# A change to a kernel

A Trainium2 kernel in raw Bass. Each change is traced through the code before it is run; then its result is given, and at the end why.

## The inputs

From the reference program:

~~~python
D_MODEL = 1024
BATCH = 1
SEQ = 512
DEPTH = 2
N_MIXERS = 2
N_HGRN_LAYERS = (DEPTH + 1) // 2
N_ATTN_LAYERS = DEPTH // 2
HGRN_EXPAND = 128
HGRN_HEADS = D_MODEL // HGRN_EXPAND
HGRN_KEY_DIM = HGRN_EXPAND
HGRN_VAL_DIM = D_MODEL // HGRN_HEADS
HGRN_QK_WIDTH = HGRN_HEADS * HGRN_KEY_DIM
HGRN_V_WIDTH = HGRN_HEADS * HGRN_VAL_DIM
HGRN_IN_WIDTH = 2 * HGRN_QK_WIDTH + 2 * HGRN_V_WIDTH
HGRN_CHUNK = 64
ATTN_HEAD_DIM = 128
DILATED_GROUPS = ((128, 1), (512, 4), (2048, 16))
HEADS_PER_GROUP = 4
N_GROUPS = len(DILATED_GROUPS)
ATTN_HEADS = HEADS_PER_GROUP * N_GROUPS
ATTN_WIDTH = ATTN_HEADS * ATTN_HEAD_DIM
ROPE_THETA = 10000.0
D_FF = ((8 * D_MODEL // 3 + 255) // 256) * 256
NORM_EPS = 1e-6
DEPTH_2 = 1
NSA_HEADS = 8
NSA_KV_GROUPS = 2
NSA_HPG = NSA_HEADS // NSA_KV_GROUPS
NSA_HEAD_DIM = 64
N_NSA_BRANCH = 3
CMP_LEN = 32
CMP_STRIDE = 16
CMP_HIDDEN = 128
SLC_LEN = 64
SLC_TOPK = 16
WINDOW = 512
Q_BLOCK = 128
FORCE_SCORE = 1.0e4
GLA_HEADS = 4
GLA_DK = 64
def setup_inputs(seed=0):
    out = dict(first_inputs(seed))
    for name, value in second_inputs(seed + 1).items():
        if name != "x":
            out[name + "_2"] = value
    return out
def setup_inputs(seed=0):
    import zlib
    import numpy as np
    out = dict(_drawn_inputs(seed))
    spreads = {}
    factors = {'hgrn_out_norm': 3.049,
     'norm_mix_2': 3.783,
     'cmp_pe_k_2': 8.0,
     'cmp_pe_v_2': 22.821,
     'gla_gate_b_2': 3.461,
     'gla_norm_2': 7.57,
     'norm_ffn_2': 12.243}
    for name, (base, spread) in spreads.items():
        noise = np.random.default_rng([zlib.crc32(name.encode()), seed]).standard_normal(out[name].shape)
        drawn = base * np.exp(spread * noise) if base else spread * noise
        out[name] = jnp.asarray(drawn.astype(out[name].dtype))
    for name, factor in factors.items():
        out[name] = (out[name] * factor).astype(out[name].dtype)
    return out
~~~

## The kernel

This version passes the check below. Parts that the changes do not touch are left out, as marked.

~~~python
import concourse.bass as bass
from concourse import mybir
from contextlib import ExitStack
F32 = mybir.dt.float32
R32 = mybir.dt.float32r
U32 = mybir.dt.uint32
ALU = mybir.AluOpType
ACT = mybir.ActivationFunctionType
AX = mybir.AxisListType
P = 128
T = 512
D = 1024
DC = D // P
# ... lines 14 to 16 left out
HEADS_H = 8
C = 128
NCH = T // C
LEVELS = 7
NORMS = 8
GROUPS = 3
HPG = 4
# ... lines 24 to 26 left out
HD = 64
NB = 32
# ... lines 29 to 35 left out
HC = FC // 2
# ... lines 37 to 57 left out
SPLIT = [(name, k) for name, units, _ in SECTIONS for k in range(units) if (name, k) not in PLAIN]
SPLIT_AT = {unit: n for n, unit in enumerate(SPLIT)}
def split_use(section, k, i=None, per=0):
    n = SPLIT_AT[(section, k)]
    done = n + 1 if i is None else i * per + (n + 1)
    if n < 2:
        return n % 2, done, None
    last, lk = SPLIT[n - 2]
    free = FIRST[last] + lk + 1
    return n % 2, done, free if i is None else i * per + free
def two_later(section, k):
    return SPLIT[SPLIT_AT[(section, k)] + 2]
def ring_use(section, k, i=None, per=0):
    n = FIRST[section] + k
    count = 16 * (n // RING + 1)
    return n % RING, count if i is None else i * (16 * per // RING) + count
def program(nc, a, out):
    names = """x_loaded norm_consts consts_loaded w_hi w_lo u_tmp u_hi u_lo_even u_lo_odd g_full g_hi g_lo o_full o_hi o_lo
        m_full m_hi m_lo spilled reloaded nsa_consts w_used h_ready sq_ready sq_sum ms_ready rstd lb_steps
        sig_f sig_q sig_g vf_ready forget key query silu_g log_f cum dec_in dec_out chunk_decay
        x_ready vt_ps vt_ready kt_ps kt_ready score_ps scores st_ps states o_ps o_sq o_ms o_rstd o_scaled
        gate_norm up_norm gate_sig gate_silu stored credit
# ... lines 80 to 82 left out
        hid_sig hid kc_ps kc_ready vc_ps vbd cs_ps cs_masked cs_max cs_sub cs_exp cs_sum cs_rec cs_gate cs_valid cs_w
# ... lines 84 to 86 left out
    with ExitStack() as ctx:
# ... lines 88 to 97 left out
        ctx.enter_context(nc.sbuf_tensor("between", [P, (us_at - arena_at) // 4 - ARENA], F32))
        h = arena[:, H_AT:ARENA].rearrange("p (c t) -> p c t", c=DC)
        hid = nc.alloc_sbuf_tensor_at("hid", [P, 2, HC, T], R32, offset=arena_at)
# ... lines 101 to 106 left out
        ident = sb("ident_sb", P)
# ... lines 108 to 123 left out
        ps = ctx.enter_context(nc.psum_tensor("ps", [P, 8, 512], F32))
        def views(used=0):
            at = [used]
# ... lines 127 to 139 left out
        take = views(used=2 * HC * T)
        sq_, sf_, sg_ = take(T), take(T), take(T)
        vf, fg, key0, qry0, lf = take(T), take(T), take(T), take(T), take(T)
# ... lines 143 to 146 left out
        vT = take(NCH, C)
        kT = take(NCH, C)
        sc_mat = take(T)
        st = take(NCH, P)
        chd = take(NCH)
# ... lines 152 to 155 left out
        take = views(used=2 * HC * T)
# ... lines 157 to 175 left out
        gsc, gst, gosq, gors = take(T), take(NCH, P), take(T), take(T)
# ... lines 177 to 180 left out
        gchd = take(2, NCH)
# ... lines 182 to 186 left out
        take = views(used=28 * T)
# ... lines 188 to 191 left out
        take = views(used=H_AT)
# ... lines 193 to 203 left out
        take = views(used=2 * HC * T)
# ... lines 205 to 217 left out
        constants = ((gains, "gains"), (ones, "ones"), (ident, "ident"), (lvl_mask, "lvl_mask"), (reset, "reset"),
# ... lines 219 to 223 left out
        def _(sp):
            for c in range(DC):
                sp.dma_start(h[:, c], a["x"][:, c]).then_inc(s["x_loaded"], 16)
            for dst, name in constants[:2]:
                sp.dma_start(dst[:], a[name]).then_inc(s["norm_consts"], 16)
            for name, units, width in SECTIONS:
                w, n0 = a["w_" + name], FIRST[name]
                k0 = 0
                if n0 == 0:
                    for k in range(RING):
                        sp.dma_start(ring[:, k, 0:width], w[k]).then_inc(w_ready[k], 16)
                    for dst, const in constants[2:]:
                        sp.dma_start(dst[:], a[const]).then_inc(s["consts_loaded"], 16)
# ... lines 237 to 251 left out
        def cnt(head, per, n):
            return per * head + n if isinstance(head, int) else head[0] * (2 * per) + (per * head[1] + n)
        def later(head, n):
            return head + n if isinstance(head, int) else (head[0], head[1] + n)
        def hgrn_unit(head, k):
            return ("hgrn", 4 * head + k) if isinstance(head, int) else ("hgrn", 4 * head[1] + k, head[0], 8)
# ... lines 258 to 269 left out
        def _(pe):
            def plain(section, k, rhs, bank, i=None, per=0, first=True, last=True, n=8):
                r, v = ring_use(section, k, i, per)
                pe.wait_ge(w_ready[r], v)
                for c in range(n):
                    m = nc.tensor.matmul(ps[:, bank], ring[:, r, c * P:(c + 1) * P], rhs(c),
                                         start=first and c == 0, stop=last and c == n - 1)
                return m
            def unit(section, k, act, bank, i=None, per=0, n=8, ready=None, part=None):
                r, v, _ = split_use(section, k, i, per)
                lo, hi = part or (0, n)
                if lo == 0:
                    pe.wait_ge(s["w_lo"], v)
                for c in range(lo, hi):
                    if ready is not None:
                        ready(c)
                    w = slice(c * P, (c + 1) * P)
                    nc.tensor.matmul(ps[:, bank], ws[:, 0, r, w], act[:, 0, c], start=c == 0, stop=False)
                    nc.tensor.matmul(ps[:, bank], ws[:, 0, r, w], act[:, 1, c], start=False, stop=False)
                    m = nc.tensor.matmul(ps[:, bank], ws[:, 1, r, w], act[:, 0, c], start=False, stop=c == n - 1)
                return m
            THIRDS = ((0, 3), (3, 6), (6, 8))
            def used(m):
                m.then_inc(s["w_used"], 1)
            def mean_square(n):
                pe.wait_ge(s["sq_sum"], 6 * (n + 1))
                nc.tensor.matmul(ps[:, 6], ones[:], nacc, start=True, stop=False)
                pe.wait_ge(s["sq_ready"], 8 * (n + 1))
                nc.tensor.matmul(ps[:, 6], ones[:], nsq[:, 3], start=False, stop=True).then_inc(s["ms_ready"], 1)
            def u_chunk(m):
# ... lines 300 to 308 stand in the diff
                        used(unit(section, j, act, j % 2, i, RING, ready=None if j else chunk))
            def ffn(f, k_upd, m):
                for half in range(2):
                    gu, down, G = f"gu{f}{'ab'[half]}", f"down{f}{'ab'[half]}", HC * (2 * f + half)
                    def tile(j, i=None, ready=None):
                        at = G + j + 1 if i is None else i * 2 + (G + j + 1)
                        pe.wait_ge(s["g_full"], at)
                        if ready is not None:
                            pe.wait_ge(s["h_ready"], h_done(k_upd - 1, DC - 2))
                        used(unit(gu, 2 * j, us, 2 * (j % 2), i, 4, ready=ready))
                        if ready is not None:
                            mean_square((1, 3, 6)[f])
                            pe.wait_ge(s["h_ready"], h_done(k_upd - 1, DC - 1))
                        used(unit(gu, 2 * j + 1, us, 2 * (j % 2) + 1, i, 4))
                    tile(0, ready=None if half else u_chunk(m))
# ... lines 324 to 330 left out
                    with pe.Fori(0, DC // 4) as i:
                        for j in range(4):
                            pe.wait_ge(s["h_ready"], i * 4 + (8 * (k_upd + half) + j + 1))
                            used(unit(down, j, hid, 4 + j % 2, i, 4, n=HC, ready=hid_chunk if j == 0 else None))
            BANK = (1, 0, 2, 3)
            FREED = ("sig_f", "query", "silu_g", "vf_ready")
            def hgrn_project(head, k, ready=None, part=None):
                name, first, *loop = hgrn_unit(head, k)
                if head != 0 and (part is None or part[0] == 0):
                    pe.wait_ge(s[FREED[k]], cnt(later(head, -1), 1, 1))
                m = unit(name, first, us, BANK[k], *loop, ready=ready, part=part)
                if part is None or part[1] == 8:
                    used(m)
            def chunk_scores(head, it, dv, k_, q_, rows, first_x=True, between=lambda n: None):
                for c in range(NCH):
                    t = slice(c * C, (c + 1) * C)
                    m = nc.tensor.matmul(ps[:, 4, t], k_[rows, t], q_[rows, t], start=True, stop=True)
                m.then_inc(s["score_ps"], 1)
                for n, levels in enumerate(LEVEL_PAIRS, 1):
# ... lines 350 to 353 left out
                    for k, l in enumerate(levels):
                        for c in range(NCH):
                            t, at = slice(c * C, (c + 1) * C), (k * NCH + c) * C // 2
                            later_half = dv[rows, l, t].rearrange("p (b h m) -> p b h m", h=2, m=1 << l)[:, :, 1]
                            m = nc.tensor.matmul(ps[:, 4 + n % 2, at:at + C // 2], dv[rows, l, t], later_half,
                                                 start=True, stop=True)
                    m.then_inc(s["score_ps"], 1)
                    if n < len(LEVEL_PAIRS):
                        between(n - 1)
            def chunk_states(keys, values):
                for c in range(NCH - 1):
                    m = nc.tensor.matmul(ps[:, 6, c * C:(c + 1) * C], keys(c), values(c), start=True, stop=True)
                m.then_inc(s["st_ps"], 1)
            def chunk_outputs(head, it, values, sc, stv, dv, rows):
                pe.wait_ge(s["scores"], cnt(head, 8, 8))
                pe.wait_ge(s["states"], cnt(head, 3, 3))
                pe.wait_ge(s["x_ready"], cnt(it, 9, 9))
                for c in range(NCH):
                    t = slice(c * C, (c + 1) * C)
                    m = nc.tensor.matmul(ps[:, 7, t], values(c), sc[:, t], start=True, stop=c == 0)
                    if c:
                        m = nc.tensor.matmul(ps[:, 7, t], stv[rows, c], dv[rows, L_STATE, t], start=False, stop=True)
                m.then_inc(s["o_ps"], 1)
            def output_mean_square(head, sq):
# ... lines 378 to 413 stand in the diff
                hgrn_project(0, k, ready=None if k else u_chunk(0))
            for k in range(2):
# ... lines 416 to 422 stand in the diff
                    w = slice(cc * width, (cc + 1) * width)
                    uh, ul = us[:, 0, c0 + cc, toks], us[:, 1, c0 + cc, toks]
                    nc.tensor.matmul(o, uh, ws[:, 0, rr, w], start=first and cc == 0, stop=False)
                    nc.tensor.matmul(o, uh, ws[:, 1, rr, w], start=False, stop=False)
                    m = nc.tensor.matmul(o, ul, ws[:, 0, rr, w], start=False, stop=last and cc == per - 1)
                return m
            mean_square(2)
            for g in range(GROUPS):
                base = 4 * (g % 2)
                for n in range(4):
                    rr, v, _ = split_use("attn_v", 4 * g + n)
# ... lines 434 to 441 left out
                    used(m)
            def qk_tile(N):
                if N >= 4:
                    pe.wait_ge(s["rope_sin"], 2 * (N - 3))
                elif N == 0:
                    pe.wait_ge(s["av_ready"], GROUPS * TT)
                used(unit("attn_qk", N, us, N % 4))
# ... lines 449 to 467 left out
            def attn_out(k):
# ... lines 469 to 478 left out
                used(m)
            def attn_core(j):
                for n, g in enumerate((1, 2, 0)):
                    pe.wait_ge(s["p_norm"], 2 * j + 1 + (g == 0))
                    for b in range(TT):
                        for half in range(2 if g == 0 else 1):
                            m = nc.tensor.transpose(SC_BANKS[g][:, b, half * P:(half + 1) * P],
                                                    SC[g][:, b, half * P:(half + 1) * P], ident[:])
# ... lines 487 to 504 left out
            for j in range(HPG):
                N = 6 * (j + 1)
# ... lines 507 to 524 left out
            def fm_tile(n):
                if n >= 2:
                    pe.wait_ge(s["nt_ready"], n - 1)
                used(unit("gla_fm", n, us, n % 2, ready=None if n else u_chunk(4)))
            def token_major(section, units, per, width, base, freed=lambda tt: None, after=lambda n: None):
                for n in range(units):
                    rr, v, _ = split_use(section, n)
# ... lines 532 to 537 left out
                    used(m)
# ... lines 539 to 542 left out
            used(unit("gla_lr", 0, us, 0))
# ... lines 544 to 553 left out
            MID_FREED = {"kv0": ("ngate_ready", 1), "kv1": ("ngate_ready", 2), "r0": ("nt_ready", 6), "k0": ("nt_ready", 7),
                         "r1": ("gr_silu", 1), "k1": ("nt_ready", 8), "q0": ("gr_silu", 2), "q1": ("nt_ready", 9),
                         "q2": ("nt_ready", 10), "q3": ("nt_ready", 11), "r2": ("nt_ready", 12), "r3": ("nt_ready", 13)}
            def mid(name, part=None):
                if part is None or part[0] == 0:
                    sem, v = MID_FREED[name]
                    pe.wait_ge(s[sem], v)
                m = unit("mid", MID_UNIT[name], us, MID_BANK[name], part=part)
                if part is None or part[1] == 8:
                    used(m)
            ROT_AFTER = (8, 9, 10, 11, 12, 13)
            ROT_BANK = (2, 3, 4, 5, 4, 5)
            def nsa_rotate(x):
# ... lines 567 to 569 left out
                elif x >= 4:
# ... lines 571 to 573 left out
            def compress_hidden(x):
                pe.wait_ge(s["kvpe"], 8 * (x + 1))
                pe.wait_ge(s["nrope_sin"], x + 1)
                for half in range(2):
# ... lines 578 to 582 left out
                    used(m)
            def compress_out():
                pe.wait_ge(s["cmp_loaded"], 32)
                pe.wait_ge(s["hid"], 2)
# ... lines 587 to 603 left out
            def gla_scores(hh, weave):
# ... lines 605 to 607 left out
                chunk_scores(I, HEADS_H + p, gdec, kg[:, p], qg[:, p], rows, first_x=hh % 2 == 0,
                             between=lambda n: mid(weave, THIRDS[n]))
            def gla_keys(p):
                pe.wait_ge(s["o_rstd"], 2 * (HEADS_H + 2 * p) + 2)
                pe.wait_ge(s["x_ready"], 9 * (HEADS_H + p) + 8)
                for c in range(NCH - 1):
                    m = nc.tensor.transpose(ps[:, 6, c * C:(c + 1) * C], gdec[:, L_END, c * C:(c + 1) * C], ident[:])
                m.then_inc(s["kt_ps"], 1)
            def gla_states(hh):
                pe.wait_ge(s["kt_ready"], HEADS_H + hh // 2 + 1)
                pe.wait_ge(s["o_rstd"], 2 * (HEADS_H + hh) + 2)
# ... lines 619 to 659 left out
            for b in range(2):
                for k in range(4):
                    tt, g = divmod(b * 4 + k, 2)
                    m = nc.tensor.transpose(ps[:, 2 + b, k * P:(k + 1) * P],
                                            sC[:, tt, 4 * g:4 * g + 4].rearrange("p h n -> p (h n)"), ident[:])
# ... lines 665 to 688 left out
            def nsa_transposes(e):
                base = ps[:, 3 * (e % 2):3 * (e % 2) + 3].rearrange("p a n -> p (a n)")
                for tt in range(TT):
                    pe.wait_ge(s["ns_scaled"], 4 * e + tt + 1)
                    for k in range(tt + 1):
                        at = KOFF[k] + (tt - k) * P
                        m = nc.tensor.transpose(base[:, at:at + P], prob[:, e % 2, OFF[tt] + k * P:OFF[tt] + (k + 1) * P],
                                                ident[:])
# ... lines 697 to 721 left out
            for j in range(DC):
# ... lines 723 to 726 left out
                used(unit("merge", 3 * j, us, b))
                used(unit("merge", 3 * j + 1, us, b + 1))
# ... lines 729 to 737 left out
                used(m)
            project("mix_out", 7, hid, s["m_lo"])
# ... lines 740 to 742 left out
        def _(act):
            def hi(section, k, i=None, per=0):
                r, v = ring_use(section, k, i, per)
                slot, _, free = split_use(section, k, i, per)
                w = WIDTH[section]
                if free is not None:
                    act.wait_ge(s["w_used"], free)
                act.wait_ge(w_ready[r], v)
                nc.scalar.copy(ws[:, 0, slot, 0:w], ring[:, r, 0:w]).then_inc(s["w_hi"], 1)
            def norm(n, nxt=None):
                m = NORM_INPUT[n]
                for c in range(DC):
                    if n == 0:
                        act.wait_ge(s["x_loaded"], 16 * 8)
                    else:
                        act.wait_ge(s["h_ready"], h_done(NORM_AFTER[n], c))
# ... lines 759 to 761 left out
                if nxt:
                    hi(nxt, 0)
# ... lines 764 to 766 left out
                for c in range(DC):
                    if c == 4:
                        hi(nxt, 1)
                    act.wait_ge(s["u_tmp"], 8 * m + c + 1)
                    nc.scalar.copy(us[:, 0, c], utmp[:, c % 4]).then_inc(s["u_hi"], 1)
            def early_norm(n, section, nxt, weights=lambda c: None):
                m = NORM_INPUT[n]
                for c in range(DC):
                    weights(c)
                    if section and c + 2 < DC:
                        hi(section, c + 2)
                    if c == DC - 2:
                        hi(nxt, 0)
                    act.wait_ge(s["h_ready"], h_done(NORM_AFTER[n], c))
# ... lines 781 to 784 left out
                    nc.scalar.copy(us[:, 0, c], utmp[:, c % 4]).then_inc(s["u_hi"], 1)
                hi(nxt, 1)
                hi(nxt, 2)
# ... lines 788 to 793 left out
            def ffn(f, nxt):
                for half in range(2):
                    gu, down, G = f"gu{f}{'ab'[half]}", f"down{f}{'ab'[half]}", HC * (2 * f + half)
                    def tile(j, i=None):
                        x = j % 2
                        at = lambda v, per: v if i is None else i * per + v
                        last = j == HC - 1
                        if last:
                            hi(down, 0)
                        elif half or j:
# ... lines 804 to 806 left out
                        hi(down, 1) if last else hi(gu, 2 * j + 3, i, 4)
                        act.wait_ge(s["g_full"], at(G + j + 3, 2))
                        dst = hid[:, 0, j] if i is None else hid[:, 0, bass.ds(i * 2 + j, 1)].rearrange("p a t -> p (a t)")
                        nc.scalar.copy(dst, gtmp[:, x]).then_inc(s["g_hi"], 1)
# ... lines 811 to 821 left out
            def decay_exps(it, dv, part):
                lo, hi, ready = ((5, 7, 2), (3, 5, 4), (0, 3, 7), (7, 8, 8))[part]
                act.wait_ge(s["dec_in"], cnt(it, 8, ready))
                nc.scalar.activation(dv[:, lo:hi], dv[:, lo:hi], ACT.Exp).then_inc(s["dec_out"], 1)
            def state_exps(it, cum, dv, ends):
# ... lines 827 to 829 left out
                nc.scalar.copy(ends, dv[:, L_STATE, C - 1::C]).then_inc(s["chunk_decay"], 1)
            def output_square(head, sq):
                act.wait_ge(s["o_ps"], cnt(head, 1, 1))
                nc.scalar.activation(sq, ps[:, 7], ACT.Square).then_inc(s["o_sq"], 1)
            def output_rstd(head, r):
                act.wait_ge(s["o_ms"], cnt(head, 1, 1))
                nc.scalar.activation(r, ps[:, 6], ACT.Ln, scale=1.0 / P, bias=eps[:, 0:1]).then_inc(s["o_rstd"], 1)
                act.wait_ge(s["o_rstd"], cnt(head, 2, 3))
                nc.scalar.activation(r, r, ACT.Exp, scale=-0.5).then_inc(s["o_rstd"], 1)
            act.wait_ge(s["credit"], 2)
            norm(0, "hgrn")
            def hgrn_sigmoid(head, k, dst, done):
                src = (1, 0, 2)[k]
                act.wait_ge(s["w_used"], cnt(head, 4, FIRST["hgrn"] + k + 1))
                if head != 0 and k:
                    act.wait_ge(s[("", "query", "silu_g")[k]], cnt(later(head, -1), 1, 1))
                nc.scalar.activation(dst, ps[:, src], ACT.Sigmoid).then_inc(s[done], 1)
# ... lines 847 to 849 left out
            def hgrn_value(head):
                act.wait_ge(s["w_used"], cnt(head, 4, FIRST["hgrn"] + 4))
                nc.scalar.copy(vf, ps[:, 3]).then_inc(s["vf_ready"], 1)
            hgrn_sigmoid(0, 0, sf_, "sig_f")
# ... lines 854 to 862 left out
            decay_exps(0, dec, 2)
            decay_exps(0, dec, 3)
            state_exps(0, bcum, dec, chd)
            hi("hgrn", 5)
            hgrn_value(0)
            hgrn_sigmoid(0, 2, sg_, "sig_g")
            hi("hgrn", 6)
            hi("hgrn", 7)
            def hgrn_head(head):
                nxt, nxt2 = later(head, 1), later(head, 2)
                more = head != HEADS_H - 1
                if more:
# ... lines 875 to 881 stand in the diff
                    decay_exps(nxt, dec, 1)
# ... lines 883 to 894 stand in the diff
                if not isinstance(head, int):
                    hi(*hgrn_unit(nxt2, 2))
                output_rstd(head, ors)
                act.wait_ge(s["o_full"], cnt(head, 1, 1))
                dst = (hid[:, 0, head] if isinstance(head, int) else
                       hid[:, 0, bass.ds(head[0] * 2 + head[1], 1)].rearrange("p a t -> p (a t)"))
                nc.scalar.copy(dst, otmp).then_inc(s["o_hi"], 1)
                if not isinstance(head, int):
                    hi(*hgrn_unit(nxt2, 3))
            over_heads(act, hgrn_head)
            early_norm(1, "hgrn_out", "gu0a")
            ffn(0, "attn_v")
            norm(2, "attn_v")
            for g in range(GROUPS):
                for k in range(4 * g + 2, 4 * g + 6):
                    hi("attn_v", k) if k < 12 else hi("attn_qk", k - 12)
                for tt in range(TT):
                    act.wait_ge(s["w_used"], FIRST["attn_v"] + 4 * (g + 1))
                    nc.scalar.copy(aV[:, g, tt], ps[:, 4 * (g % 2) + tt]).then_inc(s["av_ready"], 1)
            def qk_weights(N):
                hi("attn_qk", N) if N < 24 else hi("attn_out", N - 24)
            def take_raw(N, weights=True):
# ... lines 917 to 921 left out
                nc.scalar.copy(raw[:, N % 2], ps[:, N % 4]).then_inc(s["raw_ready"], 1)
# ... lines 923 to 930 left out
            for j in range(HPG):
                N, more = 6 * (j + 1), j + 1 < HPG
                if more:
# ... lines 934 to 939 left out
                qk_weights(N + 5) if more else hi("attn_out", 2)
                exps(j, 2)
                if more:
# ... lines 943 to 947 left out
                for n, g in enumerate((1, 2, 0)):
                    act.wait_ge(s["pt_ps"], 3 * j + n + 1)
                    if g == 0:
                        nc.scalar.copy(PTs[:, 0:1024], ps[:, 4:6].rearrange("p a n -> p (a n)")).then_inc(s["pt_ready"], 1)
                    else:
                        nc.scalar.copy(PTs[:, (g + 1) * T:(g + 2) * T], ps[:, 5 + g]).then_inc(s["pt_ready"], 1)
                if more:
                    take_raw(N + 5)
                for n, g in enumerate((1, 2, 0)):
                    act.wait_ge(s["ao_ps"], 3 * j + n + 1)
                    nc.scalar.copy(in_order(ao_split[:, 0, g * HPG + j]), by_query(g, ps[:, 4 + g])).then_inc(s["ao_hi"], 1)
            act.wait_ge(s["qk_ready"], 24)
            act.wait_ge(s["sc_masked"], GROUPS * HPG)
            for dst, name in ((rot_n, "rot_n"), (cos_n, "cos_n"), (sin_n, "sin_n"), (cmp_mask, "cmp_mask"),
                              (pos_kv, "pos_kv"), (gw2[0:RANK], "gw2")):
                act.dma_start(dst, a[name]).then_inc(s["nsa_consts"], 16)
# ... lines 964 to 974 left out
            def ahead(section, k):
                hi(*two_later(section, k))
            def take_fm(section, k, bank, dst, scale=1.0):
                act.wait_ge(s["w_used"], FIRST[section] + k + 1)
                nc.scalar.activation(dst, ps[:, bank], ACT.Copy, scale=scale).then_inc(s["nt_ready"], 1)
# ... lines 980 to 985 left out
            nc.scalar.copy(lrS[0:RANK], ps[0:RANK, 0]).then_inc(s["nt_ready"], 1)
# ... lines 987 to 996 left out
            for tt in range(TT):
                act.wait_ge(s["w_used"], FIRST["gla_v"] + 4)
                nc.scalar.copy(vG[:, tt], ps[:, 4 + tt]).then_inc(s["gv_ready"], 1)
# ... lines 1000 to 1006 left out
            for dst, name in ((w2k, "cmp_w2k"), (w2v, "cmp_w2v")):
                act.dma_start(dst, a[name]).then_inc(s["cmp_loaded"], 16)
            ahead("nsa_tm", 1)
            for tt in range(TT):
                act.wait_ge(s["w_used"], FIRST["nsa_tm"] + 2)
                nc.scalar.copy(vsw[:, tt], ps[:, tt, 0:2 * P]).then_inc(s["ntm_ready"], 1)
                nc.scalar.activation(ngate[:, tt], ps[:, tt, 2 * P:TM_COLS], ACT.Sigmoid).then_inc(s["ngate_ready"], 1)
            def mid(name, dst, scale=1.0, prepare=True):
# ... lines 1015 to 1017 left out
                take_fm("mid", k, MID_BANK[name], dst, scale)
# ... lines 1019 to 1025 left out
            def gla_keys(p):
                act.wait_ge(s["kt_ps"], HEADS_H + p + 1)
                nc.scalar.copy(gkT, ps[:, 6, 0:3 * C]).then_inc(s["kt_ready"], 1)
# ... lines 1029 to 1058 left out
            nc.scalar.copy(kc, ps[:, 2, 0:NB]).then_inc(s["kc_ready"], 1)
            act.wait_ge(s["vc_ps"], 1)
            act.wait_ge(s["kvpe_zero"], 2)
            for g in range(2):
                for k in range(4):
                    rows = slice(32 * k, 32 * k + 32)
                    nc.scalar.copy(vbd[rows, g, k * HD:(k + 1) * HD], ps[rows, 3, g * HD:(g + 1) * HD]).then_inc(s["vbd"], 1)
# ... lines 1066 to 1071 left out
            for b in range(2):
                act.wait_ge(s["ct_ps"], b + 1)
                nc.scalar.copy(PTc[:, 4 * b:4 * b + 4], ps[:, 2 + b].rearrange("p (k n) -> p k n", k=4)).then_inc(s["ct_ready"], 1)
            for n, ft in enumerate((2, 3, 0, 1)):
                act.wait_ge(s["co_ps"], n + 1)
                nc.scalar.copy(oaT[:, ft], ps[:, ft]).then_inc(s["oa_ready"], 1)
# ... lines 1078 to 1085 left out
            def nsa_copies(i, x):
                base = ps[:, 3 * x:3 * x + 3].rearrange("p a n -> p (a n)")
                act.wait_ge(s["nt_ps"], i * 2 + (x + 1))
                for k in range(3):
                    lo, hi = 512 * k, min(512 * (k + 1), 1280)
                    nc.scalar.copy(probT[:, x, lo:hi], base[:, lo:hi]).then_inc(s["npt_ready"], 1)
# ... lines 1092 to 1100 left out
            for j in range(DC):
# ... lines 1102 to 1109 left out
                nc.scalar.copy(hid[:, 0, j], mtmp[:, j % 2]).then_inc(s["m_hi"], 1)
# ... lines 1111 to 1113 left out
            for c in range(DC):
                act.wait_ge(s["credit"], 3 + c)
# ... lines 1116 to 1118 left out
        def _(pool):
            def lo(section, k, i=None, per=0):
                slot, done, _ = split_use(section, k, i, per)
                r, _ = ring_use(section, k)
                w = WIDTH[section]
                pool.wait_ge(s["w_hi"], done)
                nc.gpsimd.tensor_tensor(ws[:, 1, slot, 0:w], ring[:, r, 0:w], ws[:, 0, slot, 0:w].bitcast(F32),
                                        ALU.subtract).then_inc(s["w_lo"], 1)
            def norm(n, nxt):
                m = NORM_INPUT[n]
                for c in range(0, DC, 2):
                    if c == 4:
                        lo(nxt, 1)
# ... lines 1132 to 1134 left out
            def early_norm(n, section, nxt, weights=lambda c: None):
                m = NORM_INPUT[n]
                for c in range(DC):
                    weights(c)
                    if section and c + 2 < DC:
                        lo(section, c + 2)
                    if c == DC - 2:
                        lo(nxt, 0)
# ... lines 1143 to 1146 left out
                lo(nxt, 1)
            def ffn(f):
                for half in range(2):
                    gu, down, G = f"gu{f}{'ab'[half]}", f"down{f}{'ab'[half]}", HC * (2 * f + half)
                    def tile(j, i=None):
                        for k in range(2):
                            lo(down, k) if j == HC - 1 else lo(gu, 2 * j + 2 + k, i, 4)
                        pool.wait_ge(s["g_hi"], G + j + 1 if i is None else i * 2 + (G + j + 1))
                        dst, src = ((hid[:, 1, j], hid[:, 0, j]) if i is None else
                                    [hid[:, x, bass.ds(i * 2 + j, 1)].rearrange("p a t -> p (a t)") for x in (1, 0)])
                        nc.gpsimd.tensor_tensor(dst, gtmp[:, j % 2], src.bitcast(F32), ALU.subtract).then_inc(s["g_lo"], 1)
# ... lines 1158 to 1161 left out
                    for j in range(2, DC):
                        lo(down, j)
                    if half == 0:
                        lo(f"gu{f}b", 0)
                        lo(f"gu{f}b", 1)
            def decayed(it, dv, k_, q_, operands=(), between={}):
                for sem, v in operands:
                    pool.wait_ge(sem, v)
                for n, l in enumerate((6, 5, 4, 3, 2, 1, 0, L_END, L_STATE)):
                    if n in between:
                        between[n]()
# ... lines 1173 to 1184 left out
                    nc.gpsimd.tensor_tensor(x[:, :, 1], x[:, :, 1], qq[:, :, 1], ALU.mult).then_inc(s["x_ready"], 1)
            def hgrn_decayed(head, between):
                x = (head if isinstance(head, int) else head[1]) % 2
                decayed(head, dec, key[x], qry[x], ((s["query"], cnt(head, 1, 1)), (s["key"], cnt(head, 1, 1))), between)
            lo("hgrn", 0)
            norm(0, "hgrn")
            lo("hgrn", 2)
            lo("hgrn", 3)
            hgrn_decayed(0, {4: lambda: lo("hgrn", 4), 8: lambda: lo("hgrn", 5)})
            lo("hgrn", 6)
            lo("hgrn", 7)
# ... lines 1196 to 1205 stand in the diff
                nc.gpsimd.tensor_tensor(dst, otmp, src.bitcast(F32), ALU.subtract).then_inc(s["o_lo"], 1)
                if not isinstance(head, int):
                    lo(*hgrn_unit(nxt2, 3))
            over_heads(pool, hgrn_head)
            early_norm(1, "hgrn_out", "gu0a")
            ffn(0)
            lo("attn_v", 0)
            norm(2, "attn_v")
            for k in range(2, 12):
                lo("attn_v", k)
            lo("attn_qk", 0)
            lo("attn_qk", 1)
            def times_cos(N):
                lo("attn_qk", N + 2) if N + 2 < 24 else lo("attn_out", N - 22)
# ... lines 1220 to 1223 left out
            for k in range(2, 6):
                lo("attn_out", k)
            def out_weights(c):
                if c == 4:
                    for k in range(10, 14):
                        lo("attn_out", k)
                if c < 6:
                    lo("attn_out", c + 6 if c < 4 else c + 10)
            early_norm(3, None, "gu1a", out_weights)
            ffn(1)
            def ahead(section, k):
                lo(*two_later(section, k))
# ... lines 1236 to 1238 left out
            def times_cos(x):
                dst = q_n[:, x - 2] if x >= 2 else k_n[:, x]
# ... lines 1241 to 1243 left out
                nc.gpsimd.tensor_tensor(dst, dst, cos_n[:], ALU.mult).then_inc(s["nrope_cos"], 1)
            lo("gla_fm", 0)
# ... lines 1246 to 1255 left out
            decayed(HEADS_H, gdec, kg[:, 0], qg[:, 0], between={4: lambda: ahead("nsa_tm", 0), 7: lambda: ahead("nsa_tm", 1)})
            mid("kv0", "kv1", "r0", "k0", "r1")
            decayed(HEADS_H + 1, gdec, kg[:, 1], qg[:, 1], between={4: lambda: mid("k1"), 7: lambda: times_cos(0), 8: lambda: times_cos(1)})
            lo("mid", MID_UNIT["q2"])
# ... lines 1260 to 1262 left out
            for j in range(DC):
                for k in range(2):
                    lo("merge", 3 * (j + 1) + k) if j + 1 < DC else lo("mix_out", k)
                pool.wait_ge(s["m_hi"], j + 1)
                nc.gpsimd.tensor_tensor(hid[:, 1, j], mtmp[:, j % 2], hid[:, 0, j].bitcast(F32), ALU.subtract
# ... lines 1268 to 1271 left out
        def _(dve):
            def norm(n, done=None):
# ... lines 1274 to 1279 left out
                for c in range(DC):
                    if m is not None and c >= 4:
                        dve.wait_ge(s["u_lo_odd"] if c % 2 else s["u_lo_even"], 4 * m + (c - 4) // 2 + 1)
                    nc.vector.scalar_tensor_tensor(out=h[:, c] if m is None else utmp[:, c % 4], in0=h[:, c],
                                                   scalar=gains[:, n, c:c + 1], in1=rs[:], op0=ALU.mult, op1=ALU.mult
                                                   ).then_inc(done if m is None else s["u_tmp"], 1)
# ... lines 1286 to 1297 left out
            def early_input(n, c):
# ... lines 1299 to 1301 left out
                dve.wait_ge(s["h_ready"], h_done(NORM_AFTER[n], c))
# ... lines 1303 to 1310 left out
            def residual_and_input(section, norm):
                for c in range(DC):
                    dve.wait_ge(s["w_used"], FIRST[section] + c + 1)
                    nc.vector.tensor_tensor(h[:, c], h[:, c], ps[:, c % 2], ALU.add).then_inc(s["h_ready"], 1)
                    early_input(norm, c)
            def residual(section, base, norm=None):
                loops = DC if norm is None else DC // 2
                with dve.Fori(0, loops // 2) as i:
                    for j in range(2):
                        dve.wait_ge(s["w_used"], i * 2 + (FIRST[section] + j + 1))
                        hj = h[:, bass.ds(i * 2 + j, 1)].rearrange("p a t -> p (a t)")
                        nc.vector.tensor_tensor(hj, hj, ps[:, base + j], ALU.add).then_inc(s["h_ready"], 1)
                for j in range(loops, DC):
                    dve.wait_ge(s["w_used"], FIRST[section] + j + 1)
                    nc.vector.tensor_tensor(h[:, j], h[:, j], ps[:, base + j % 2], ALU.add).then_inc(s["h_ready"], 1)
# ... lines 1326 to 1353 left out
            nc.vector.memset(eps[:], EPS).then_inc(s["credit"], 1)
            nc.vector.memset(chd, 0.0).then_inc(s["credit"], 1)
            nc.vector.memset(start[:, 0:1], 0.0).then_inc(s["g_full"], 2)
            nc.vector.memset(start[:, 1:2], 0.0).then_inc(s["h_ready"], 2)
            nc.vector.memset(start[:, 3:4], 0.0).then_inc(s["merged"], 2)
            nc.vector.memset(lbt[:, 7, 0:1], 0.0).then_inc(s["o_lo"], 1)
            nc.vector.memset(start[:, 2:3], 0.0).then_inc(s["o_rstd"], 2)
# ... lines 1361 to 1373 left out
            def end_exponents(b, dv):
                b2 = b.rearrange("p (c t) -> p c t", c=NCH)
                nc.vector.tensor_tensor(dv[:, L_END].rearrange("p (c t) -> p c t", c=NCH),
                                        b2[:, :, C - 1:C].broadcast_to((P, NCH, C)), b2, ALU.subtract
# ... lines 1378 to 1383 left out
            def gather_scores(head, sc, after=lambda n: None):
                dve.wait_ge(s["score_ps"], cnt(head, 5, 1))
                nc.vector.tensor_tensor(sc.rearrange("p (c t) -> p c t", c=NCH), ps[:, 4].rearrange("p (c t) -> p c t", c=NCH),
                                        ident[:, None, :].broadcast_to((P, NCH, P)), ALU.mult).then_inc(s["scores"], 1)
                after(0)
                for n, levels in enumerate(LEVEL_PAIRS, 1):
                    dve.wait_ge(s["score_ps"], cnt(head, 5, n + 1))
                    for k, l in enumerate(levels):
                        done, mm = LEVELS - l, 1 << l
                        dve.wait_ge(s["scores"], cnt(head, 8, done))
                        pv = ps[:, 4 + n % 2, k * T // 2:(k + 1) * T // 2].rearrange("p (c b m) -> p c b m", c=NCH, m=mm)
                        sv = sc.rearrange("p (c b h m) -> p c b h m", c=NCH, h=2, m=mm)[:, :, :, 1]
                        mk = lvl_mask[:, l].rearrange("p (b m) -> p b m", m=mm)[:, None].broadcast_to((P, NCH, P // 2 // mm, mm))
                        nc.vector.memset(waited[:], 0.0)
                        nc.vector.copy_predicated(sv, mk.bitcast(U32), pv).then_inc(s["scores"], 1)
                        after(done)
            def chain_states(head, it, stv, ends):
                dve.wait_ge(s["st_ps"], cnt(head, 1, 1))
                nc.vector.tensor_copy(stv[:, 1], ps[:, 6, 0:C]).then_inc(s["states"], 1)
                for c in (1, 2):
                    dve.wait_ge(s["states"], cnt(head, 3, c))
                    dve.wait_ge(s["chunk_decay"], cnt(it, 1, 1))
                    nc.vector.scalar_tensor_tensor(out=stv[:, c + 1], in0=stv[:, c], scalar=ends[:, c:c + 1],
# ... lines 1407 to 1417 stand in the diff
            nc.vector.tensor_tensor(lbt[:, 3], lbl[:, 0], lbl[:, 1], ALU.max).then_inc(lbs, 1)
            dve.wait_ge(lbs, 1)
            nc.vector.tensor_tensor(lbt[:, 3], lbt[:, 3], lbl[:, 2], ALU.max).then_inc(lbs, 1)
            dve.wait_ge(lbs, 2)
            for r in range(3):
                nc.vector.tensor_tensor(lbt[:, r], lbl[:, r], lbt[:, 3], ALU.subtract).then_inc(lbs, 1)
            dve.wait_ge(lbs, 6)
            nc.vector.tensor_tensor(lbt[:, 3], lbt[:, 0], lbt[:, 1], ALU.add).then_inc(lbs, 1)
            dve.wait_ge(lbs, 7)
            nc.vector.tensor_tensor(lbt[:, 3], lbt[:, 3], lbt[:, 2], ALU.add).then_inc(lbs, 1)
            dve.wait_ge(lbs, 8)
# ... lines 1429 to 1434 left out
            def hgrn_gates(head):
                x = (head if isinstance(head, int) else head[1]) % 2
                col = bass.ds(head[0] * 2 + head[1], 1) if not isinstance(head, int) else slice(head, head + 1)
                dve.wait_ge(s["sig_f"], cnt(head, 1, 1))
# ... lines 1439 to 1442 left out
                nc.vector.tensor_tensor(qry[x], sq_, ps[:, 0], ALU.mult).then_inc(s["query"], 1)
# ... lines 1444 to 1449 left out
            def hgrn_head(head):
                nxt = later(head, 1)
                more = head != HEADS_H - 1
                def prepare(n):
# ... lines 1454 to 1456 left out
                    if not more:
                        return
                    if n == 0:
                        hgrn_gates(nxt)
                    if n == 2:
                        dve.wait_ge(s["log_f"], cnt(nxt, 1, 1))
                        dve.wait_ge(s["dec_out"], cnt(head, 5, 5))
                        cumulate(nxt, bcum, lf)
# ... lines 1465 to 1468 left out
                if more:
                    end_exponents(bcum, dec)
                dve.wait_ge(s["o_lo"], cnt(head, 1, 1))
                head_output(head, hgain, ors, otmp, sgl, otmp, s["o_full"])
            over_heads(dve, hgrn_head)
            residual_and_input("hgrn_out", 1)
            ffn(0, 2)
            norm(2)
            def rope(N):
                dve.wait_ge(s["raw_ready"], N + 1)
                for lower in (0, 64):
                    src, dst = slice(lower, lower + 64), slice(64 - lower, 128 - lower)
                    nc.vector.tensor_tensor(tsin[dst, N % 2], ps[src, N % 4], sin_a[src], ALU.mult
# ... lines 1482 to 1538 left out
            for j in range(HPG):
                N, more = 6 * (j + 1), j + 1 < HPG
                if more:
# ... lines 1542 to 1545 left out
                if more:
# ... lines 1547 to 1549 left out
                if more:
# ... lines 1551 to 1553 left out
                if more:
                    rope(N + 5)
            for n in range(DC):
                dve.wait_ge(s["w_used"], FIRST["attn_out"] + n // 4 * 8 + 4 + n % 4 + 1)
                nc.vector.tensor_tensor(h[:, n], h[:, n], ps[:, n], ALU.add).then_inc(s["h_ready"], 1)
                early_input(3, n)
            ffn(1, 4)
            norm(4, s["h_ready"])
# ... lines 1562 to 1567 left out
            def add_sin(x):
                dst = q_n[:, x - 2] if x >= 2 else k_n[:, x]
                dve.wait_ge(s["nrope_sin"], x + 1)
                dve.wait_ge(s["nrope_cos"], x + 1)
                nc.vector.tensor_tensor(dst, dst, nsin[:, x % 2], ALU.add).then_inc(s["nrope"], 1)
            def block_inputs(x):
                dve.wait_ge(s["kvpe_zero"], 2)
                dve.wait_ge(s["nt_ready"], 6 + x)
                for g in range(2):
# ... lines 1577 to 1579 left out
                    for odd in range(2):
                        for hi in range(2):
                            dst = kvp[odd * HD:(odd + 1) * HD, x, 8 * hi:8 * hi + 8, g * NB:g * NB + 31]
                            nc.vector.tensor_tensor(dst, kv[:, odd, :, hi:hi + 31],
                                                    pos[:, odd, 8 * hi:8 * hi + 8, None].broadcast_to((HD, 8, 31)),
                                                    ALU.add).then_inc(s["kvpe"], 1)
            def hidden_silu(x):
                dve.wait_ge(s["hid_sig"], x + 1)
                if x == 0:
                    nc.vector.tensor_tensor(hidk, hsig[:, 0], ps[:, 2, 0:2 * NB], ALU.mult).then_inc(s["hid"], 1)
# ... lines 1590 to 1595 left out
                m.then_inc(s["hid"], 1)
# ... lines 1597 to 1625 left out
            def gla_scaled(hh):
                I = HEADS_H + hh
                dve.wait_ge(s["o_rstd"], 2 * I + 4)
# ... lines 1629 to 1750 left out
def kernel(**inputs):
# ... lines 1752 to 1755 left out
    def fm(w):
        K, N = w.shape
# ... lines 1758 to 1768 left out
    for n, (gate, up, w_down) in enumerate(ffns):
        both = np.stack([fm(gate), fm(up)], 1).reshape(2, 2 * HC, P, D)
# ... lines 1771 to 1802 left out
    gate = fm(wr)
# ... lines 1804 to 1858 left out
~~~

## The check

Each version is built for the chip and then run in the instruction-level simulator with its race detector on. The run must end, and the outputs must be finite and agree with the reference within bounds. A version can fail by a data race, a semaphore race, a deadlock, NaN or inf, wrong values, a read of memory that it has not written, or a refusal by the build. The simulator fills memory that was never written with NaN and refuses most reads of bytes that still belong to an earlier tile. The race detector takes semaphore waits and drains, with what follows from them, as order. Queue order serves between TensorE's matmuls and transposes, except in the row-tile case below; on another engine it does not order a compute instruction's write after an earlier compute instruction's read, whatever the distance. It also counts as data races, when nothing orders them, two engines on one PSUM bank and 32-partition quadrant, reads included; two matmuls from different row tiles of one tiling mode into one bank and quadrant; and two Pool instructions in which different Q7 cores both read or both write the same 16 partitions, the cores being counted from each operand's start partition. A wait on an engine's compute instruction covers its earlier compute instructions. Most reads of SBUF or PSUM bytes last written under another tensor's name are refused, padding included.

## Change 1, to the kernel above

~~~diff
--- before.py
+++ after.py
@@ -300,9 +300,9 @@
                 def ready(c):
                     pe.wait_ge(s["u_lo_odd"] if c % 2 else s["u_lo_even"], 4 * m + c // 2 + 1)
                 return ready
-            def project(section, k_upd, act, sem, credit=0):
+            def project(section, k_upd, act, sem):
                 def chunk(c):
-                    pe.wait_ge(sem, c + 1 + credit)
+                    pe.wait_ge(sem, c + 1)
                 with pe.Fori(0, DC // RING) as i:
                     for j in range(RING):
                         pe.wait_ge(s["h_ready"], i * RING + (8 * k_upd + j + 1))
@@ -378,36 +378,57 @@
                 pe.wait_ge(s["o_sq"], cnt(head, 1, 1))
                 nc.tensor.matmul(ps[:, 6], ones[:], sq, start=True, stop=True).then_inc(s["o_ms"], 1)
             ALL = slice(0, P)
+            LAST_HEAD = ((0, 3, 5), (0, 5, 6), (1, 0, 1))
+            def hgrn_out(k, lo, hi):
+                if lo == 0:
+                    pe.wait_ge(s[("query", "sig_f")[k]], HEADS_H)
+                m = unit("hgrn_out", k, hid, k, ready=lambda c: pe.wait_ge(s["o_lo"], c + 2), part=(lo, hi))
+                if hi == DC:
+                    used(m)
             def hgrn_head(head):
                 nxt, nxt2 = later(head, 1), later(head, 2)
+                last = head == HEADS_H - 1
                 pe.wait_ge(s["vf_ready"], cnt(head, 1, 1))
-                pe.wait_ge(s["o_rstd"], cnt(head, 2, 2))
+                if not last:
+                    pe.wait_ge(s["o_rstd"], cnt(head, 2, 2))
                 for c in range(NCH):
-                    m = nc.tensor.transpose(ps[:, 6, c * C:(c + 1) * C], vf[:, c * C:(c + 1) * C], ident[:])
+                    m = nc.tensor.transpose(ps[:, 3 if last else 6, c * C:(c + 1) * C], vf[:, c * C:(c + 1) * C], ident[:])
                 m.then_inc(s["vt_ps"], 1)
                 x = (head if isinstance(head, int) else head[1]) % 2
                 pe.wait_ge(s["key"], cnt(head, 1, 1))
                 pe.wait_ge(s["query"], cnt(head, 1, 1))
-                more = head != HEADS_H - 1
+                more = not last
                 chunk_scores(head, head, dec, key[x], qry[x], ALL,
-                             between=lambda n: hgrn_project(nxt, 2, part=THIRDS[n]) if more else None)
+                             between=lambda n: hgrn_project(nxt, 2, part=THIRDS[n]) if more else hgrn_out(*LAST_HEAD[n]))
                 pe.wait_ge(s["vt_ready"], cnt(head, 1, 1))
+                if last:
+                    pe.wait_ge(s["o_rstd"], 2 * head + 2)
                 pe.wait_ge(s["x_ready"], cnt(head, 9, 8))
                 for c in range(NCH - 1):
                     m = nc.tensor.transpose(ps[:, 6, c * C:(c + 1) * C], dec[:, L_END, c * C:(c + 1) * C], ident[:])
                 m.then_inc(s["kt_ps"], 1)
                 if more:
                     hgrn_project(nxt, 3, part=(0, 4))
+                else:
+                    hgrn_out(0, 6, 7)
                 pe.wait_ge(s["kt_ready"], cnt(head, 1, 1))
                 chunk_states(lambda c: kT[:, c], lambda c: vT[:, c])
                 if more:
                     hgrn_project(nxt, 3, part=(4, 8))
+                else:
+                    hgrn_out(1, 1, 3)
                 chunk_outputs(head, head, lambda c: vT[:, c], sc_mat, st, dec, ALL)
                 if not isinstance(head, int):
                     hgrn_project(nxt2, 0)
+                elif more:
+                    hgrn_out(0, 0, 3)
+                else:
+                    hgrn_out(1, 3, 5)
                 output_mean_square(head, osq)
                 if not isinstance(head, int):
                     hgrn_project(nxt2, 1)
+                elif last:
+                    hgrn_out(1, 5, 7)
             pe.wait_ge(s["norm_consts"], 32)
             mean_square(0)
             for k in range(4):
@@ -416,7 +437,11 @@
                 hgrn_project(1, k)
             pe.wait_ge(s["consts_loaded"], ALL_CONSTANTS)
             over_heads(pe, hgrn_head)
-            project("hgrn_out", 0, hid, s["o_lo"], credit=1)
+            hgrn_out(0, 7, DC)
+            hgrn_out(1, 7, DC)
+            for k in range(2, DC):
+                pe.wait_ge(s["h_ready"], k + 1)
+                used(unit("hgrn_out", k, hid, k % 2))
             ffn(0, 1, 1)
             def by_tokens(o, rr, per, width, c0, toks, first, last):
                 for cc in range(per):
@@ -875,7 +900,7 @@
                     hgrn_sigmoid(nxt, 0, sf_, "sig_f")
                     hgrn_sigmoid(nxt, 1, sq_, "sig_q")
                 act.wait_ge(s["vt_ps"], cnt(head, 1, 1))
-                nc.scalar.copy(vT, ps[:, 6].rearrange("p (c t) -> p c t", c=NCH)).then_inc(s["vt_ready"], 1)
+                nc.scalar.copy(vT, ps[:, 6 if more else 3].rearrange("p (c t) -> p c t", c=NCH)).then_inc(s["vt_ready"], 1)
                 if more:
                     hgrn_log(nxt)
                     decay_exps(nxt, dec, 0)
@@ -883,12 +908,12 @@
                 act.wait_ge(s["kt_ps"], cnt(head, 1, 1))
                 nc.scalar.copy(kT[:, 0:3], ps[:, 6, 0:3 * C].rearrange("p (c t) -> p c t", c=3)).then_inc(s["kt_ready"], 1)
                 if more:
+                    hi(*hgrn_unit(nxt2, 0)) if not isinstance(head, int) else hi("hgrn_out", 0)
                     decay_exps(nxt, dec, 2)
-                    hi(*hgrn_unit(nxt2, 0)) if not isinstance(head, int) else hi("hgrn_out", 0)
                     decay_exps(nxt, dec, 3)
                     hgrn_value(nxt)
+                    hi(*hgrn_unit(nxt2, 1)) if not isinstance(head, int) else hi("hgrn_out", 1)
                     hgrn_sigmoid(nxt, 2, sg_, "sig_g")
-                    hi(*hgrn_unit(nxt2, 1)) if not isinstance(head, int) else hi("hgrn_out", 1)
                 output_square(head, osq)
                 if more:
                     state_exps(nxt, bcum, dec, chd)
@@ -1196,10 +1221,10 @@
             def hgrn_head(head):
                 nxt, nxt2 = later(head, 1), later(head, 2)
                 if not isinstance(head, int):
-                    hgrn_decayed(nxt, {4: lambda: lo(*hgrn_unit(nxt2, 0)), 8: lambda: lo(*hgrn_unit(nxt2, 1))})
+                    hgrn_decayed(nxt, {4: lambda: lo(*hgrn_unit(nxt2, 0)), 7: lambda: lo(*hgrn_unit(nxt2, 1))})
                     lo(*hgrn_unit(nxt2, 2))
                 elif head == HEADS_H - 2:
-                    hgrn_decayed(nxt, {7: lambda: lo("hgrn_out", 0), 8: lambda: lo("hgrn_out", 1)})
+                    hgrn_decayed(nxt, {4: lambda: lo("hgrn_out", 0), 7: lambda: lo("hgrn_out", 1)})
                 pool.wait_ge(s["o_hi"], cnt(head, 1, 1))
                 dst, src = ((hid[:, 1, head], hid[:, 0, head]) if isinstance(head, int) else
                             [hid[:, x, bass.ds(head[0] * 2 + head[1], 1)].rearrange("p a t -> p (a t)") for x in (1, 0)])
@@ -1407,11 +1432,12 @@
                                                    in1=ps[:, 6, c * C:(c + 1) * C], op0=ALU.mult, op1=ALU.add
                                                    ).then_inc(s["states"], 1)
             def head_output(head, gain, r, tmp, gate, dst, done):
-                dve.wait_ge(s["o_rstd"], cnt(head, 2, 4))
-                nc.vector.scalar_tensor_tensor(out=tmp, in0=ps[:, 7], scalar=gain[:, 0:1], in1=r,
+                dve.wait_ge(s["o_ps"], cnt(head, 1, 1))
+                nc.vector.scalar_tensor_tensor(out=tmp, in0=ps[:, 7], scalar=gain[:, 0:1], in1=gate,
                                                op0=ALU.mult, op1=ALU.mult).then_inc(s["o_scaled"], 1)
                 dve.wait_ge(s["o_scaled"], cnt(head, 1, 1))
-                nc.vector.tensor_tensor(dst, tmp, gate, ALU.mult).then_inc(done, 1)
+                dve.wait_ge(s["o_rstd"], cnt(head, 2, 4))
+                nc.vector.tensor_tensor(dst, tmp, r, ALU.mult).then_inc(done, 1)
             norm(0)
             dve.wait_ge(s["consts_loaded"], ALL_CONSTANTS)
             lbs = s["lb_steps"]
~~~

### Trace

1. The hunks, in order.
- `project` loses `credit`; the wait is `c + 1`.
- PE: new `hgrn_out(k, lo, hi)` on banks 0 and 1, with waits on `query`, `sig_f`, `o_lo`. Head 7 transposes `vf` into bank 3, and its `o_rstd` wait moves below `vt_ready`.
- PE tail: the `hgrn_out` loop is unrolled, banks `k % 2`, wait `h_ready >= k + 1`.
- ACT: the `vT` copy reads bank 3 on head 7.
- ACT: two `hi` calls move earlier, before `decay_exps(nxt, dec, 2)` and before `hgrn_sigmoid(nxt, 2, ...)`.
- Pool: the `lo` hooks move, 8 to 7 in the loop and 7/8 to 4/7 for head 6.
- DVE `head_output`: the first instruction waits on `o_ps`, reads bank 7 and `gate`; the second waits on `o_rstd` and multiplies by `r`.

2. `project` without credit. The printed call that remains is `project("mix_out", 7, hid, s["m_lo"])`, which used the default 0, so its count stays `c + 1`.

3. Coverage of the parts. Unit 0 runs (0,3) in head 6, then (3,5), (5,6), (6,7) in head 7, then (7,8). Unit 1 runs (0,1), (1,3), (3,5), (5,7), (7,8). Each chunk 0 to 7 appears once and in order; `start=c == 0` falls on the first part of each bank. `LAST_HEAD` has three entries; `score_ps` counts 5 per head, so `LEVEL_PAIRS` has 4 entries and `between` is called with 0, 1, 2. `used` fires for unit 0, then unit 1, so `w_used` keeps its order.

4. Are banks 0 and 1 free in time? DVE reads bank 0 in `tensor_tensor(qry[x], sq_, ps[:, 0], ...)`; `query >= 8` is head 7's read. ACT's sigmoid of bank 0 produces `sq_`; the wait before that DVE line is in lines left out. Bank 1 is released by `sig_f >= 8`, the semaphore that `FREED` gives bank 1. Head 7's gates run in DVE's head 6 at `prepare(0)`, ahead of PE's `chunk_outputs(6)`, so the `query` wait can be met.

5. `o_lo` counts. One credit plus one per head gives `o_lo = c + 2` once `hid[:, 1, c]` is written. Head 6 needs chunks 0 to 2, `o_lo >= 4`, long met. Head 7 needs chunk 5 (`>= 7`) and chunk 6 (`>= 8`). Value 8 follows `o_hi(6)`, `o_full(6)`, `o_rstd(6)` and `o_ms(6)`, all from PE work in head 6. On Pool it comes after `hgrn_decayed(7)`, which needs only decays and gates. Chunk 7 (`>= 9`) sits after the head loop, so no cycle forms through `o_lo`.

6. Bank 3 on head 7. ACT's `hgrn_value(7)` is the last reader, and PE's first wait `vf_ready >= 8` covers it. Does ACT overwrite `vT` while head 6's matmuls read it? ACT waits on `vt_ps >= 8`, raised by a PE instruction later than `chunk_outputs(6)`, which covers the earlier ones. Bank 6 is next written by the key transposes, behind `o_rstd >= 16`, equal to `cnt(7, 2, 2)`.

7. The moved `hi` calls. For head h, `hi(nxt2, 0)` needs unit (nxt, 2) used, which completes in the third `between` of `chunk_scores(h)`, before `kt_ps(h)`, which ACT has already waited for. `hi(nxt2, 1)` needs unit (nxt, 3), the same `w_used` value as `hgrn_value(nxt)` just above it. The order of `w_hi` increments is unchanged. Pool's hook 7 therefore waits on PE's `hgrn_project(nxt, 3, part=(4, 8))` in head h, which needs no `x_ready` of `nxt`; PE asks for `cnt(nxt, 9, 8)` only in the next head. The hooks close without deadlock.

8. Tail loop. `h_ready` has 2 credits; DVE's add for c raises it to c + 3. Unit k waits for k + 1, the add for c = k − 2 on the same bank: k = 2 waits for 3, k = 7 for 8. The bank is released in time.

9. `head_output`, old order. The first instruction waited for `o_rstd >= cnt(head, 2, 4)`, for head 0 the value 4: two credits, then `Ln` and `Exp`. On ACT these follow `output_square`, and they depend on `o_ms`, which PE raises after `pe.wait_ge(s["o_sq"], ...)`. DVE's read of `ps[:, 7]` therefore came after ACT's `activation(sq, ps[:, 7], ACT.Square)` had completed.

10. New order, head 0. `chunk_outputs` ends with `m.then_inc(s["o_ps"], 1)`, value 1. ACT waits `act.wait_ge(s["o_ps"], cnt(head, 1, 1))` and reads `ps[:, 7]`, all 128 partitions. DVE waits `dve.wait_ge(s["o_ps"], cnt(head, 1, 1))`, the same value, and reads `in0=ps[:, 7]`. Both reads hang on one increment.

11. Does another DVE wait place its read after the square? The waits ahead in DVE's head are `score_ps`, `scores`, `log_f(nxt)`, `dec_out >= cnt(head, 5, 5)`, `st_ps`, `states`, `chunk_decay(head)` and `o_lo >= 1`. `log_f(nxt)` comes from `hgrn_log(nxt)`, which stands above `output_square(head)` on ACT. The `dec_out` and `chunk_decay` values belong to `state_exps` of head 0, in ACT's prologue. `o_lo >= 1` is the credit. `end_exponents(bcum, dec)` writes for head 1 and waits for nothing from ACT's `state_exps(1)` in its printed lines. Lines 1465 to 1468 and the end of `end_exponents` are left out. No printed wait reaches `o_sq`, `o_ms` or `o_rstd` of this head before the read.

12. Does ACT's square wait for DVE's read instead? `output_square` has only the `o_ps` wait. The ACT waits above it are `kt_ps(0)`, `dec_in` of head 1 and `w_used`, all raised before DVE reaches `head_output(0)`; `o_scaled` is not among them. The Trainium skill, page "PSUM — Partial Sum Buffer", states that a ScalarE read with a VectorE read on one bank and quadrant raises a collision, and the check counts such a pair as a data race. The two reads of bank 7 are unordered from head 0 on.

13. Remaining effects of that hunk. For HGRN `tmp` and `dst` are both `otmp`, with the `o_scaled` wait between the two instructions; the first write follows `o_lo >= cnt(head, 1, 1)`, which covers the previous head's readers. The product `ps * gain * gate * r` is the same up to rounding. One tensor input is in PSUM, which is legal. `sgl` is now read one instruction earlier; its writer is in lines left out.

14. Weighing. The unrolled projection, the bank 3 transpose and the moved weight splits each close on a printed wait. The bank 7 reads by ACT and DVE lose the `o_rstd` wait that separated them, and neither waits on the other on any schedule. The pair is met in head 0, before any of the head 6 and 7 code runs. The forecast is a data race, a PSUM bank conflict on bank 7.

Verdict before the run: it fails with a data race (chance of passing: 5 in 100).

### Result

The version failed with a data race.

~~~text
PsumBankConflict: PSUM bank conflict (core 0): Activation READ(ps) and the earlier DVE READ(ps) both use PSUM bank 7, partitions 0-31, and nothing orders them: the earlier instruction is DVE instruction #93 and engine Activation is only synchronized with DVE instructions through #92.
Prior Instruction I-11787 : DVE TensorScalarPtr wait:S[o_ps]>=R[DVE_tmp_11683] out=[dt.float32@arena_set+24068:[[28736, 128], [1, 512]]] in=[dt.float32@ps_set+3584:[[4096, 128], [1, 512]], dt.float32@small_set:[[16, 128], [1, 1]], dt.float32@arena_set+15360:[[28736, 128], [1, 512]]] op0=AluOpType.mult reverse0=False op1=AluOpType.mult reverse1=False apply_transpose=False is_tensor_scalar_addr=False is_scalar_tensor_tensor=True is_tensor_tensor_scan=False negate_second_output=False  update:S[o_scaled]++1
Current Instruction I-8483 : ACT Activation wait:S[o_ps]>=R[Activation_tmp_8433] out=[dt.float32@arena_set+23044:[[28736, 128], [1, 512]]] in=[dt.float32@ps_set+3584:[[4096, 128], [1, 512]], 0, 1, 0] func=ActivationFunctionType.Square  update:S[o_sq]++1
~~~

## Trying a fix

Step 10 found it: the message's I-11787 is the gain-and-gate product waiting on `o_ps`, I-8483 is ACT's Square on the same wait, both reading bank 7. The DVE read must follow the square; `o_sq` supplies exactly that, with the early gate product kept before `o_rstd`.

~~~diff
--- before.py
+++ after.py
@@ -1433,5 +1433,5 @@
                                                    ).then_inc(s["states"], 1)
             def head_output(head, gain, r, tmp, gate, dst, done):
-                dve.wait_ge(s["o_ps"], cnt(head, 1, 1))
+                dve.wait_ge(s["o_sq"], cnt(head, 1, 1))
                 nc.vector.scalar_tensor_tensor(out=tmp, in0=ps[:, 7], scalar=gain[:, 0:1], in1=gate,
                                                op0=ALU.mult, op1=ALU.mult).then_inc(s["o_scaled"], 1)
~~~

`output_square` raises `o_sq` once per head, and PE already waits for `cnt(head, 1, 1)`, so the count fits. The square waits for `o_ps`, so PE's writes stay covered, and the old, later `o_rstd` wait shows that no cycle is added. The next write of bank 7 still waits for DVE's next `scores`. The remaining risk is a fault in heads 6 and 7 that the early stop hid; their printed waits close. Chance of passing: 85 in 100.

The patched version passed the check.

The pass confirms that waiting on `o_sq` cures the fault; the patched version was not run on a chip. It gives up only the overlap of the two reads; the gate product still precedes DVE's wait on `o_rstd`. "The DVE read must follow the square" is stricter than the rule: an order either way between the two reads would do. One forecast phrase fails for head 7: "The next write of bank 7 still waits for DVE's next `scores`". The next printed write is `attn_v`'s with `base` 4, ordered through the `o_lo` waits of `hgrn_out`. No other hunk was tested alone.

## Why change 1 failed

The Trainium skill, page "PSUM — Partial Sum Buffer", gives the rule: two engines on one bank and quadrant at the same time collide, reads included. By that page a run on a chip would end with an error status and mostly wrong data for the readers when they overlap; this was not run on a chip. Before the change, `o_rstd` at `cnt(head, 2, 4)` separated the reads through `o_sq`, `o_ms`, `Ln` and `Exp`.

The trace in hindsight. The forecast was right, and step 10 decided it. Steps 11 and 12 present their lists of waits as complete, and they are not: step 11 omits the `sig_f` wait in `hgrn_gates(nxt)`, and step 12 omits ACT's waits on `vt_ps`, `w_ready`, `query` and `silu_g`. None of these orders the two reads, so the conclusions stand. Step 5 says that `hgrn_decayed(7)` "needs only decays and gates", but its two `lo` hooks also wait on `w_hi`; the PE units that free those weight slots run in head 6, so no cycle follows from them.

Steps 4, 11 and 13 rested on left-out lines, and step 11 inferred the owner of the fifth `dec_out` count from the partly printed `state_exps`, whose `chunk_decay` increment is printed. The message settles step 11: nothing unseen ordered the pair. The patched version's pass shows that the checker found no fault in the bank 0 release of step 4 or the earlier `sgl` read of step 13. The message holds the `o_ps` count in registers, but its DVE instruction #93 is the first one of `head_output(0)`, which confirms step 14's "met in head 0". The trace named no second fault, and the run showed none.

To carry over. When a change moves a PSUM read to an earlier wait, list every other engine that reads or writes that bank in the same quadrant, and check that one access waits on the other's increment, or on that of a later compute instruction or drain of the other's engine, directly or through a chain of waits. Two readers on different engines that the same matmul semaphore releases are not ordered with each other by that semaphore alone.
